# A change to a kernel

A Trainium2 kernel in Tile. Each change is traced through the code before it is run; then its result is given, and at the end why.

## The inputs

From the reference program:

~~~python
D_MODEL = 1024
BATCH = 1
SEQ = 512
DEPTH = 2
N_MIXERS = 2
N_A = (DEPTH + 1) // 2
N_B = DEPTH // 2
MLA_HEADS = 16
MLA_Q_RANK = 512
MLA_KV_RANK = 256
MLA_NOPE = 64
MLA_ROPE = 32
MLA_V = 64
MLA_IN = MLA_Q_RANK + MLA_KV_RANK + MLA_ROPE
DSA_HEADS = 16
DSA_KV_HEADS = 4
DSA_GROUP = DSA_HEADS // DSA_KV_HEADS
DSA_HEAD_DIM = 64
IDX_HEADS = 8
IDX_DIM = 64
TOPK_MAX = 256
DSA_IN = (DSA_HEADS * DSA_HEAD_DIM + 2 * DSA_KV_HEADS * DSA_HEAD_DIM
          + IDX_HEADS * IDX_DIM + IDX_DIM + IDX_HEADS)
MEM_LEN = 256
XA_HEADS = 4
XA_HEAD_DIM = D_MODEL // XA_HEADS
FFN_HIDDEN = -(-8 * D_MODEL // (3 * 256)) * 256
REL_BUCKETS = 32
REL_MAX_DIST = 128
Q_BLOCK = 128
ROPE_BASE = 10000.0
LN_EPS = 1e-5
RMS_EPS = 1e-6
ALPHA = (2 * DEPTH) ** 0.25
BETA = (8 * DEPTH) ** -0.25
kernel_name = "hybrid_mla_dsa_deepnorm_block"
gather_rows = jax.vmap(lambda table, idx: table[idx])
_drawn_inputs = setup_inputs
def setup_inputs(seed: int = 0) -> dict:
    key = jax.random.key(seed)
    ks = jax.random.split(key, 24)
    f32 = jnp.float32
    def w(k, shape, fan_in, scale=1.0):
        return jax.random.normal(k, shape, f32) * (fan_in ** -0.5) * scale
    x = jax.random.normal(ks[0], (BATCH, SEQ, D_MODEL), f32)
    mem = jax.random.normal(ks[1], (BATCH, MEM_LEN, D_MODEL), f32)
    offset = jax.random.randint(ks[2], (BATCH, 1), 0, 1024, dtype=jnp.int32)
    positions = (offset + jnp.arange(SEQ, dtype=jnp.int32)[None, :]).astype(jnp.int32)
    rel_bias = jax.random.normal(ks[3], (REL_BUCKETS, DSA_HEADS), f32) * 0.5
    return {
        "x": x,
        "mem": mem,
        "positions": positions,
        "rel_bias": rel_bias,
        "mla_w_in": w(ks[4], (N_A, D_MODEL, MLA_IN), D_MODEL),
        "mla_q_norm": 1.0 + 0.01 * jax.random.normal(ks[5], (N_A, MLA_Q_RANK), f32),
        "mla_w_uq": w(ks[6], (N_A, MLA_Q_RANK, MLA_HEADS * (MLA_NOPE + MLA_ROPE)), MLA_Q_RANK),
        "mla_kv_norm": 1.0 + 0.01 * jax.random.normal(ks[7], (N_A, MLA_KV_RANK), f32),
        "mla_w_ukv": w(ks[8], (N_A, MLA_KV_RANK, MLA_HEADS * (MLA_NOPE + MLA_V)), MLA_KV_RANK),
        "mla_w_o": w(ks[9], (N_A, MLA_HEADS * MLA_V, D_MODEL), MLA_HEADS * MLA_V, BETA),
        "dsa_w_in": w(ks[10], (N_B, D_MODEL, DSA_IN), D_MODEL),
        "dsa_w_o": w(ks[11], (N_B, DSA_HEADS * DSA_HEAD_DIM, D_MODEL), DSA_HEADS * DSA_HEAD_DIM, BETA),
        "xa_w_q": w(ks[12], (DEPTH, D_MODEL, D_MODEL), D_MODEL),
        "xa_w_kv": w(ks[13], (DEPTH, D_MODEL, 2 * D_MODEL), D_MODEL),
        "xa_w_o": w(ks[14], (DEPTH, D_MODEL, D_MODEL), D_MODEL, BETA),
        "ffn_w_in": w(ks[15], (DEPTH, D_MODEL, 2 * FFN_HIDDEN), D_MODEL),
        "ffn_w_down": w(ks[16], (DEPTH, FFN_HIDDEN, D_MODEL), FFN_HIDDEN, BETA),
        "ln_g": 1.0 + 0.01 * jax.random.normal(ks[17], (DEPTH, 3, D_MODEL), f32),
        "ln_b": 0.01 * jax.random.normal(ks[18], (DEPTH, 3, D_MODEL), f32),
    }
def setup_inputs(seed=0):
    import zlib
    import numpy as np
    out = dict(_drawn_inputs(seed))
    spreads = {}
    factors = {'mla_q_norm': 8.0, 'mla_kv_norm': 8.0}
    for name, (base, spread) in spreads.items():
        noise = np.random.default_rng([zlib.crc32(name.encode()), seed]).standard_normal(out[name].shape)
        drawn = base * np.exp(spread * noise) if base else spread * noise
        out[name] = __import__('jax').numpy.asarray(drawn.astype(out[name].dtype))
    for name, factor in factors.items():
        out[name] = (out[name] * factor).astype(out[name].dtype)
    return out
~~~

## The kernel

This version passes the check below. Parts that the changes do not touch are left out, as marked.

~~~python
import math
from contextlib import ExitStack
import numpy as np
import concourse.bass as bass
import concourse.tile as tile
from concourse import mybir
from concourse.masks import make_identity
from concourse._compat import with_exitstack
F32 = mybir.dt.float32
FR = mybir.dt.float32r
I32 = mybir.dt.int32
AF = mybir.ActivationFunctionType
ALU = mybir.AluOpType
AX = mybir.AxisListType
PSUM = bass.MemoryType.PSUM
DRAM = bass.MemoryType.DRAM
P = 128
S = 512
D = 1024
NT = S // P
NK = D // P
MEM = 256
FFN = 2816
NJ = FFN // P
FFN_GROUPS = ((0, 4), (4, 8), (8, 12), (12, 16), (16, 22))
NG = len(FFN_GROUPS) - 1
FS = FFN_GROUPS[NG][0] * P
ALPHA = 4.0 ** 0.25
LN_EPS = 1e-5
RMS_EPS = 1e-6
BIG = 2.0 ** 100
TOPK = 128
GW = 640
WARM = 8
INV_FREQ = [1.0, 0.5623413324356079, 0.3162277638912201, 0.17782793939113617,
# ... lines 36 to 38 left out
BUCKET_LO = [0, 1, 2, 3, 4, 5, 6, 7, 8, 9, 10, 11, 12, 13, 14, 15, 16, 19, 21, 24, 27, 31, 35, 40,
# ... lines 40 to 48 left out
    lo = np.array(BUCKET_LO, np.float32)
    hi = np.concatenate([lo[1:], [np.float32(3e38)]])
    lo[0] = -3e38
# ... lines 52 to 54 left out
    oh = ((d[None] >= lo[:, None]) & (d[None] < hi[:, None])).astype(np.float32)
    return c, oh
@with_exitstack
def tile_hybrid_mla_dsa_deepnorm_block(ctx: ExitStack, tc: tile.TileContext, A: dict, out: bass.AP):
    nc = tc.nc
    cp = ctx.enter_context(tc.tile_pool(name="cp", bufs=1))
    wp = ctx.enter_context(tc.tile_pool(name="wp", bufs=5))
    tp = ctx.enter_context(tc.tile_pool(name="tp", bufs=2))
    pp = ctx.enter_context(tc.tile_pool(name="pp", bufs=4, space=PSUM))
    dp = ctx.enter_context(tc.tile_pool(name="dp", bufs=1, space=DRAM))
    uid = [0]
    def nm(s):
        uid[0] += 1
        return f"{s}_{uid[0]}"
    def t2(dt=F32, shape=(P, 512)):
        return tp.tile(list(shape), dt, tag="t2", name=nm("t2"), bufs=37)
    def t8(dt=FR, shape=(P, 4, 512)):
        return tp.tile(list(shape), dt, tag="t8", name=nm("t8"), bufs=9)
    def small(n=1):
        return tp.tile([P, n], F32, tag="sm", name=nm("sm"), bufs=32)
    def bank(tag, shape=(P, 512)):
        return pp.tile(list(shape), F32, tag=tag, name=nm("ps"))
    def split(h, l, src, eng=None):
        nc.scalar.copy(h, src)
        (eng or nc.vector).tensor_tensor(l, src, h.bitcast(F32), op=ALU.subtract)
    def split_pe(h, l, ps):
        nc.scalar.copy(h, ps)
        nc.tensor.matmul(ps, identn, h, start=False, stop=True, skip_group_check=True)
        nc.scalar.copy(l, ps)
    def chunk(src, shape, eng=None):
        n = int(np.prod(shape[1:]))
        raw = wp.tile([P, 1024], F32, tag="raw", name=nm("raw"), bufs=4)
        nc.sync.dma_start(raw[:, :n], src)
        h = wp.tile([P, 1024], FR, tag="wh", name=nm("wh"))
        l = wp.tile([P, 1024], FR, tag="wl", name=nm("wl"))
        split(h[:, :n], l[:, :n], raw[:, :n], eng)
        if len(shape) == 2:
            return h[:, :n], l[:, :n]
        k = shape[1]
        return (h[:, :n].rearrange("p (k m) -> p k m", k=k), l[:, :n].rearrange("p (k m) -> p k m", k=k))
    def mm3(ps, st, mv, start, stop, more=False):
        nc.tensor.matmul(ps, st[0], mv[0], start=start, stop=False, skip_group_check=more)
        nc.tensor.matmul(ps, st[0], mv[1], start=False, stop=False, skip_group_check=more)
        nc.tensor.matmul(ps, st[1], mv[0], start=False, stop=stop, skip_group_check=more)
    ident = cp.tile([P, P], F32, name="ident")
    make_identity(nc, ident)
    warm = pp.tile([P, 512], F32, tag="b", name="warm")
    for _ in range(WARM):
        nc.tensor.matmul(warm[:, 0:P], ident, ident, start=True, stop=True)
    identr = cp.tile([P, P], FR, name="identr")
    nc.vector.tensor_copy(identr, ident)
    identn = cp.tile([P, P], FR, name="identn")
# ... lines 107 to 111 left out
    cst = cp.tile([P, 8], F32, name="cst")
    mhalf = cp.tile([P, 1], F32, name="mhalf")
    nc.gpsimd.memset(mhalf, -0.5)
    X = [None, None]
    def x_of(tt):
        return X[tt // 2][:, tt % 2]
    def load_x(src):
        for i in range(2):
            X[i] = t8(F32, (P, 2, D))
            nc.sync.dma_start(X[i], src[2 * P * i:2 * P * i + 2 * P, :].rearrange("(t p) d -> p t d", p=P))
    xsp = dp.tile([S, D], F32, name="xsp")
    scr = dp.tile([5, 16, P, GW], F32, name="scr")
    vscr = dp.tile([16, GW], F32, name="vscr")
    flag = cp.tile([1, 1], I32, name="flag")
    ones = cp.tile([P, 1], F32, name="ones")
    nc.gpsimd.memset(ones, 1.0)
    def hi_lo(src, rows, cols):
        res = []
        for op, arg in ((ALU.arith_shift_right, 16), (ALU.bitwise_and, 0xFFFF)):
            i_ = t2(I32)
            f_ = t2()
            nc.vector.tensor_scalar(i_[:rows, :cols], src, arg, None, op0=op)
            nc.vector.tensor_copy(f_[:rows, :cols], i_[:rows, :cols])
            res.append(f_)
        return res
    raw_x = [t8(F32) for _ in range(2)]
    raw_w = [wp.tile([P, 4, 256], F32, tag="raw", name=nm("raw"), bufs=4) for _ in range(2)]
# ... lines 139 to 147 left out
    NR, NC = 73, 7
    def general_bias():
# ... lines 150 to 170 left out
        with tc.If(r != 0):
            pk_, pq_ = t2(I32), tp.tile([P, NT], I32, tag="sm", name=nm("sm"), bufs=32)
# ... lines 173 to 216 left out
        for oh, (lo, hi) in zip(ohs, cols):
            nc.sync.dma_start(oh[0:32, 0:hi - lo], A["onehot"][:, lo:hi])
        yield
        for oh, (lo, hi) in zip(ohs, cols):
# ... lines 221 to 226 left out
    def bias_rows(h):
        dst = scr[0, h]
        nc.sync.dma_start(bass.AP(tensor=dst.tensor, offset=dst.offset, ap=[[GW + 1, P], [1, GW - 1]]),
                          vscr[h:h + 1, 0:GW - 1].broadcast_to((P, GW - 1)))
    def rstd_of(var, scale, eps):
        a = small()
        nc.gpsimd.tensor_scalar(a, var, scale, eps, op0=ALU.mult, op1=ALU.add)
        b = small()
        nc.gpsimd.tensor_tensor(b, a, mhalf, op=ALU.pow)
        return b
    def k_of(tiles, k):
        h, l = tiles[k // 4]
        return h[:, k % 4], l[:, k % 4]
    def load_ln(i, j):
        gb = t8(F32, (P, 2, D))
        nc.sync.dma_start(gb[:, 0], A["ln_g"][i, j:j + 1].broadcast_to((P, D)))
        nc.sync.dma_start(gb[:, 1], A["ln_b"][i, j:j + 1].broadcast_to((P, D)))
        return gb
    LASTS = (((0, 512), (512, 1024)), ((0, 704), (704, 1024)))
    TAIL = ((0, 256), (256, 512))
    class Norm:
        def __init__(self, gb, last=False, spill=False):
            self.gb, self.last, self.spill = gb, last, spill
            self.stats = {}
            self.XT = None if last else [(t8(), t8()) for _ in range(2)]
        def stat(self, tt, n, c0=0, c1=512):
            if tt not in self.stats:
                self.stats[tt] = small(24)
                self.ns = {**getattr(self, "ns", {}), tt: 0}
            i = self.ns[tt]
            self.ns[tt] += 1
            nc.vector.bn_stats(self.stats[tt][:, 6 * i:6 * i + 6], x_of(tt)[:, 512 * n + c0:512 * n + c1])
        def finish(self, tt):
# ... lines 260 to 288 left out
            if self.spill:
                nc.sync.dma_start(xsp[P * tt:P * tt + P, :], x_of(tt))
    def residual(ps, tt, n, first, c0=0, c1=512):
        x = x_of(tt)[:, 512 * n + c0:512 * n + c1]
        ps = ps[:, c0:c1]
        if first:
            nc.vector.scalar_tensor_tensor(x, x, ALPHA, ps, op0=ALU.mult, op1=ALU.add)
        else:
            nc.vector.tensor_tensor(x, x, ps, op=ALU.add)
    def out_proj(src, w, kc, norm, first):
        nk = 2 * kc
        for n in range(2):
            ws = [chunk(w(n, c), (P, 2, 512)) for c in range(kc)] if n else None
            if n == 0:
                ps = [bank("b") for _ in range(NT)]
                for c in range(kc):
                    wh, wl = chunk(w(n, c), (P, 2, 512))
                    for i in range(2):
                        k = 2 * c + i
                        sh, sl = src(k)
                        for tt in range(NT):
                            ts_ = slice(P * tt, P * tt + P)
                            mm3(ps[tt], (sh[:, ts_], sl[:, ts_]), (wh[:, i], wl[:, i]), k == 0, k == nk - 1)
                for tt in range(NT):
                    residual(ps[tt], tt, n, first)
                    if norm:
                        norm.stat(tt, n)
            else:
                for tt in range(NT):
                    ts_ = slice(P * tt, P * tt + P)
                    parts = TAIL if norm.last and tt == NT - 1 else ((0, 512),)
                    for c0, c1 in parts:
                        p1 = bank("b")
                        for k in range(nk):
                            sh, sl = src(k)
                            wh, wl = ws[k // 2]
                            mm3(p1[:, c0:c1], (sh[:, ts_], sl[:, ts_]), (wh[:, k % 2, c0:c1], wl[:, k % 2, c0:c1]), k == 0, k == nk - 1)
                        if tt and c0 == 0:
                            norm.finish(tt - 1)
                        residual(p1, tt, n, first, c0, c1)
                        norm.stat(tt, n, c0, c1)
                norm.finish(NT - 1)
    HALVES = ((0, 256), (256, 512))
    def proj(ps, w, XT, cols):
        for k in range(NK):
            xh, xl = k_of(XT, k)
            mm3(ps[:, cols[0]:cols[1]], (w[0][:, k], w[1][:, k]),
                (xh[:, cols[0]:cols[1]], xl[:, cols[0]:cols[1]]), k == 0, k == NK - 1)
    def proj_tiles(ws, XT, halves):
        pss = [bank("a") for _ in ws]
        if halves:
            for cols in HALVES:
                for ps, w in zip(pss, ws):
                    proj(ps, w, XT, cols)
        else:
            for ps, w in zip(pss, ws):
                proj(ps, w, XT, (0, 512))
        return pss
    class Softmax:
        def __init__(self, parts):
            self.parts = parts
            self.nb, self.sm = small(4), small(4)
        def exp(self, i, src, scale, in1=None):
            Sx, nb = self.parts[i], self.nb[:, i:i + 1]
            if in1 is not None:
                nc.vector.tensor_tensor_reduce(out=Sx, in0=src, in1=in1, op0=ALU.add, op1=ALU.min,
                                               scale=-scale, scalar=3e38, accum_out=nb)
                src, scale = Sx, -1.0
            else:
                nc.vector.tensor_reduce(nb, src, axis=AX.X, op=ALU.max)
                nc.vector.tensor_scalar(nb, nb, -scale, None, op0=ALU.mult)
            nc.scalar.activation(Sx, src, AF.Exp, bias=nb, scale=scale, accum_out=self.sm[:, i:i + 1])
        def bcast(self, dst):
            rc = small(4)
            nc.vector.reciprocal(rc, self.sm)
            nc.gpsimd.tensor_copy(dst, rc.unsqueeze(2).broadcast_to((P, 4, 64)))
            return self.parts
        def normalise(self):
            rc = small(4)
            nc.vector.reciprocal(rc, self.sm)
            for i, Sx in enumerate(self.parts):
                nc.vector.tensor_scalar(Sx, Sx, rc[:, i:i + 1], None, op0=ALU.mult)
            return self.parts
    def ts_of(tt):
        return slice(P * tt, P * tt + P)
    XT = [(t8(), t8()) for _ in range(2)]
# ... lines 375 to 377 left out
    def trig():
# ... lines 379 to 384 left out
        for _ in range(2):
# ... lines 386 to 390 left out
        MAGIC = 1.5 * 2.0 ** 23
# ... lines 392 to 410 left out
    TK, T0, T1 = t2(), t2(), t2()
# ... lines 412 to 414 left out
    for c in range(4):
        h, l = XT[c // 2]
        rx, rw = raw_x[c // 2], raw_w[c // 2]
        if c % 2 == 0:
            wh = wp.tile([P, 4, 256], FR, tag="wh", name=nm("wh"))
            wl = wp.tile([P, 4, 256], FR, tag="wl", name=nm("wl"))
        step = 1 if c == 0 else 2
# ... lines 422 to 443 left out
    steps = trig()
    def rms_t(ps, n, tt, g, dst):
        jk = t2()
        ss = small()
        nc.scalar.activation(jk[:, :n], ps[:, :n], AF.Square, accum_out=ss)
        rs = rstd_of(ss, 1.0 / n, RMS_EPS)
        cn = t2()
        nc.vector.scalar_tensor_tensor(cn[:, :n], ps[:, :n], rs, g, op0=ALU.mult, op1=ALU.mult)
        pt = bank("b", (P, 4, P))
        for k in range(n // P):
            nc.tensor.transpose(pt[:, k], cn[:, P * k:P * k + P], ident)
        ts_ = slice(P * tt, P * tt + P)
        split(dst[0][:, :, ts_], dst[1][:, :, ts_], pt[:, 0:n // P])
    MSC = 96.0 ** -0.5
    wts = {}
    V = {}
    OF = {}
# ... lines 461 to 469 left out
        ts_ = slice(P * kt, P * kt + P)
# ... lines 471 to 476 left out
        ps = bank("a")
# ... lines 478 to 506 left out
        pr, e = h // 2, h % 2
# ... lines 508 to 524 left out
        nc.vector.tensor_tensor(tq, pq, (T0, T1)[e], op=ALU.mult)
# ... lines 526 to 528 left out
    def mla_scores(h, q):
# ... lines 530 to 533 left out
        for qt in range(NT):
            n = P * (qt + 1)
            N = max(n, 256)
# ... lines 537 to 541 left out
    def mla_t(h, sx):
        pr, e = h // 2, h % 2
        if e == 0:
            OF[pr] = t2(), t2(F32, (P, 4, 2, 64))
        of, rb = OF[pr]
        Ss = sx.bcast(rb[:, :, e])
        PT = []
# ... lines 549 to 562 left out
        pr, e = h // 2, h % 2
        of, rb = OF[pr]
# ... lines 565 to 591 left out
    for h in range(16):
        PT = mla_t(h, Ss.pop(h))
# ... lines 594 to 606 left out
    def load_mem():
        m = []
        for c in range(2):
            raw = wp.tile([P, 4, 256], F32, tag="raw", name=nm("raw"), bufs=4)
            nc.sync.dma_start(raw, A["memT"][c])
            for i in range(2):
                h, l = t2(FR, (P, 2, 256)), t2(FR, (P, 2, 256))
                split(h, l, raw[:, 2 * i:2 * i + 2])
                m += [(h[:, 0], l[:, 0]), (h[:, 1], l[:, 1])]
        return m
    def xa_kv(i, hd, m):
        pk = bank("a", (P, 2, 256))
        for dt in range(2):
            wh, wl = chunk(A["xa_k"][i, 2 * hd + dt], (P, NK, P))
            for k in range(NK):
                mm3(pk[:, dt], (wh[:, k], wl[:, k]), m[k], k == 0, k == NK - 1)
        Kt = (t2(FR, (P, 2, 256)), t2(FR, (P, 2, 256)))
        split(Kt[0], Kt[1], pk)
        ws = [chunk(A["xa_v"][i, hd, c], (P, 4, 256)) for c in range(2)]
        pv = bank("a", (P, 2, 256))
        for mt in range(2):
            for k in range(NK):
                ms = slice(P * mt, P * mt + P)
                w = ws[k // 4]
                mm3(pv[:, mt], (m[k][0][:, ms], m[k][1][:, ms]), (w[0][:, k % 4], w[1][:, k % 4]), k == 0, k == NK - 1)
        Vt = (t2(FR, (P, 2, 256)), t2(FR, (P, 2, 256)))
        split(Vt[0], Vt[1], pv)
        return Kt, Vt
    def cross(i, XT, m, kv0):
        OT = []
        kvs = {0: kv0}
        def q_proj(hd):
            ws = [chunk(A["xa_q"][i, 2 * hd + dt], (P, NK, P)) for dt in range(2)]
            pq = proj_tiles(ws, XT, hd == 0)
            Q = []
            for dt in range(2):
                q = (t2(FR), t2(FR))
                split(q[0], q[1], pq[dt])
                Q.append(q)
            return Q
        def scores(hd, Q):
            Kt = kvs[hd][0]
            Sp = [t2(), t2()]
            sx = Softmax([Sp[qt // 2][:, 256 * (qt % 2):256 * (qt % 2) + 256] for qt in range(NT)])
            for qt in range(NT):
                ps = bank("b")
                ts_ = slice(P * qt, P * qt + P)
                for dt in range(2):
                    mm3(ps[:, 0:256], (Q[dt][0][:, ts_], Q[dt][1][:, ts_]), (Kt[0][:, dt], Kt[1][:, dt]), dt == 0, dt == 1)
                sx.exp(qt, ps[:, 0:256], 1.0 / 16.0)
            return sx
        def pv(hd, sx):
            Ss = sx.normalise()
            Vt = kvs[hd][1]
            PT = []
            for mb in range(2):
                pt = bank("a")
                for qt in range(NT):
                    nc.tensor.transpose(pt[:, P * qt:P * qt + P], Ss[qt][:, P * mb:P * mb + P], ident)
                p_ = (t2(FR), t2(FR))
                split(p_[0], p_[1], pt)
                PT.append(p_)
            for dt in range(2):
                po = bank("a")
                ds_ = slice(P * dt, P * dt + P)
                for mb in range(2):
                    mm3(po, (Vt[0][:, mb, ds_], Vt[1][:, mb, ds_]), PT[mb], mb == 0, mb == 1)
                o = (t2(FR), t2(FR))
                split(o[0], o[1], po)
                OT.append(o)
        Q = q_proj(0)
        for hd in range(4):
            Ss = scores(hd, Q)
            if hd < 3:
                Q = q_proj(hd + 1)
                kvs[hd + 1] = xa_kv(i, hd + 1, m)
            pv(hd, Ss)
        return OT
    def sp_operands(e, o):
        lo, hi = slice(0, 256), slice(256, 512)
        s12, s34 = t2(), t2()
        g = nc.gpsimd
        a11, oh, ol = t2(FR), t2(FR), t2(FR)
        split(a11[:, lo], a11[:, hi], e[:, lo])
        split(oh, ol, o)
        g.tensor_tensor(s12[:, lo], e[:, hi], o[:, hi], op=ALU.add)
        g.tensor_tensor(s12[:, hi], s12[:, lo], e[:, lo], op=ALU.subtract)
        g.tensor_tensor(s34[:, lo], e[:, lo], e[:, hi], op=ALU.subtract)
        g.tensor_tensor(s34[:, hi], o[:, lo], s12[:, hi], op=ALU.subtract)
        s12h, s12l, s34h, s34l = t2(FR), t2(FR), t2(FR), t2(FR)
        split(s12h, s12l, s12)
        split(s34h, s34l, s34)
        return {"A11": (a11[:, lo], a11[:, hi]), "A12": (oh[:, lo], ol[:, lo]), "A22": (oh[:, hi], ol[:, hi]),
                "S1": (s12h[:, lo], s12l[:, lo]), "S2": (s12h[:, hi], s12l[:, hi]),
                "S3": (s34h[:, lo], s34l[:, lo]), "S4": (s34h[:, hi], s34l[:, hi])}
    def sp_weights(src):
        r1, r2, r3 = t8(F32), t8(F32), t8(F32)
        nc.sync.dma_start(r1, src[:, 0:4])
        nc.sync.dma_start(r2, src[:, 4:8])
        def half(r, i):
            return r[:, 2 * i:2 * i + 2].rearrange("p a b -> p (a b)")
        B11, B12, B22, B21, T2, T3 = half(r1, 0), half(r1, 1), half(r2, 0), half(r2, 1), half(r3, 0), half(r3, 1)
        g = nc.gpsimd
        g.tensor_tensor(T3, B22, B12, op=ALU.subtract)
        g.tensor_tensor(B12, B12, B11, op=ALU.subtract)
        g.tensor_tensor(T2, B22, B12, op=ALU.subtract)
        return {"B11": B11, "T1": B12, "B22": B22, "B21": B21, "T2": T2, "T3": T3}
    def sp_steps(pairs, W, touched):
        c1, c2 = [bank("b"), bank("b")], [bank("b"), bank("b")]
        def radd(ps, tt, n):
            x = x_of(tt)[:, 512 * n:512 * n + 512]
            if (tt, n) in touched:
                nc.vector.tensor_tensor(x, x, ps, op=ALU.add)
            else:
                nc.vector.scalar_tensor_tensor(x, x, ALPHA, ps, op0=ALU.mult, op1=ALU.add)
                touched.add((tt, n))
        prods = (("A11", "B11", c1, True, (0, 0)), ("A12", "B21", c2, True, (0, 0)),
                 ("S2", "T2", c1, False, (0, 1)), ("S1", "T1", c2, True, (2, 1)),
                 ("S4", "B22", c2, False, (0, 1)), ("S3", "T3", c1, False, (2, 1)),
                 ("A22", "T4", c1, False, (2, 0)))
        for op, wn, ps, start, (t0, n) in prods:
            h = wp.tile([P, 1024], FR, tag="wh", name=nm("wh"))
            l = wp.tile([P, 1024], FR, tag="wl", name=nm("wl"))
            split(h, l, W[wn])
            if wn == "B21":
                nc.gpsimd.tensor_tensor(W["B21"], W["B21"], W["T2"], op=ALU.subtract)
                W["T4"] = W["B21"]
            yield
            for t in range(2):
                ts_ = slice(P * t, P * t + P)
                for i, pr in enumerate(pairs):
                    cs = slice(512 * i, 512 * i + 512)
                    mm3(ps[t], (pr[op][0][:, ts_], pr[op][1][:, ts_]), (h[:, cs], l[:, cs]),
                        start and i == 0, i == len(pairs) - 1, not start)
                radd(ps[t], t0 + t, n)
            yield
    def up_operands(XT):
        (b1h, b1l), (b2h, b2l) = XT
        lo, hi = slice(0, 256), slice(256, 512)
        ops = {"B11": [(b1h[:, k, lo], b1l[:, k, lo]) for k in range(4)],
               "B21": [(b2h[:, k, lo], b2l[:, k, lo]) for k in range(4)],
               "B22": [(b2h[:, k, hi], b2l[:, k, hi]) for k in range(4)],
               "T1": [], "T2": [], "T3": [], "T4": []}
        g = nc.gpsimd
        for kp in range(2):
            c1, c2 = slice(256 * kp, 256 * kp + 256), slice(512 + 256 * kp, 768 + 256 * kp)
            q = {n: t2(F32, (P, 2, 256)) for n in ("T1", "T2", "T3", "T4")}
            g.tensor_tensor(q["T1"], X[1][:, :, c1], X[0][:, :, c1], op=ALU.subtract)
            g.tensor_tensor(q["T3"], X[1][:, :, c2], X[1][:, :, c1], op=ALU.subtract)
            g.tensor_tensor(q["T2"], X[1][:, :, c2], q["T1"], op=ALU.subtract)
            g.tensor_tensor(q["T4"], X[0][:, :, c2], q["T2"], op=ALU.subtract)
            for n in ("T3", "T2", "T4", "T1"):
                pt = bank("b", (P, 2, 2, P))
                for k in range(2):
                    for tt in range(2):
                        nc.tensor.transpose(pt[:, k, tt], q[n][:, tt, P * k:P * k + P], ident)
                pt = pt.rearrange("p k t n -> p k (t n)")
                if n == "T1":
                    h, l = b1h[:, 2 * kp:2 * kp + 2, hi], b1l[:, 2 * kp:2 * kp + 2, hi]
                else:
                    h, l = t2(FR, (P, 2, 256)), t2(FR, (P, 2, 256))
                split(h, l, pt)
                ops[n] += [(h[:, k], l[:, k]) for k in range(2)]
        return ops
    def up_weights(src, W):
        r1, r2 = (wp.tile([P, 1024], F32, tag="raw", name=nm("raw"), bufs=4) for _ in range(2))
        lo, hi = slice(0, 512), slice(512, 1024)
        nc.sync.dma_start(r2, src[1])
        nc.sync.dma_start(r1, src[0])
        g = nc.gpsimd
        def km(a, c):
            return a[:, c].rearrange("p (k m) -> p k m", k=4)
        def both(r, names):
            h = wp.tile([P, 1024], FR, tag="wh", name=nm("wh"))
            l = wp.tile([P, 1024], FR, tag="wl", name=nm("wl"))
            split(h, l, r)
            for n, c in zip(names, (lo, hi)):
                W[n] = km(h, c), km(l, c)
        h, l = t2(FR), t2(FR)
        split(h, l, r2[:, hi])
        W["A22"] = km(h, lo), km(l, lo)
        g.tensor_tensor(r2[:, hi], r1[:, lo], r2[:, hi], op=ALU.add)
        g.tensor_tensor(r1[:, lo], r2[:, lo], r1[:, lo], op=ALU.subtract)
        yield
        both(r2, ("A11", "S1"))
        g.tensor_tensor(r2[:, lo], r2[:, hi], r2[:, lo], op=ALU.subtract)
        g.tensor_tensor(r2[:, hi], r1[:, hi], r2[:, lo], op=ALU.subtract)
        yield
        both(r2, ("S2", "S4"))
        yield
        both(r1, ("S3", "A12"))
        yield
    def up_block(W, prep, ops, steps):
        next(prep, None)
        pa, pc = bank("a"), bank("a")
        lo, hi = slice(0, 256), slice(256, 512)
        a, b, c = pa[:, lo], pc[:, hi], pc[:, lo]
        def prod(ps, w, x, start):
            for k in range(4):
                mm3(ps, (W[w][0][:, k], W[w][1][:, k]), ops[x][k], start and k == 0, k == 3, True)
        sg, t = t2(), t2()
        prod(a, "A11", "B11", True)
        nc.scalar.copy(sg[:, lo], a)
        prod(c, "S1", "T1", True)
        nc.scalar.copy(t[:, hi], c)
        next(steps, None)
        next(prep, None)
        prod(a, "S2", "T2", False)
        nc.scalar.copy(t[:, lo], a)
        prod(c, "S4", "B22", False)
        nc.vector.tensor_tensor(sg[:, hi], c, t[:, lo], op=ALU.add)
        next(steps, None)
        next(prep, None)
        prod(a, "S3", "T3", False)
        nc.vector.tensor_tensor(t[:, hi], a, t[:, hi], op=ALU.add)
        prod(b, "A12", "B21", True)
        nc.vector.tensor_tensor(sg[:, lo], b, sg[:, lo], op=ALU.add)
        next(steps, None)
        next(prep, None)
        nc.scalar.activation(sg, sg, AF.Silu)
        prod(a, "A22", "T4", False)
        nc.vector.tensor_tensor(sg[:, hi], t[:, hi], sg[:, hi], op=ALU.mult)
        nc.vector.tensor_tensor(sg[:, lo], a, sg[:, lo], op=ALU.mult)
        next(steps, None)
        return sg
    def ffn(i, XT, norm_of, between=None):
        touched = set()
        steps = iter(())
        def gate(pg, pu):
            sg = t2()
            nc.scalar.activation(sg, pg, AF.Silu)
            nc.vector.tensor_tensor(sg, pu, sg, op=ALU.mult)
            return sg
        def ahead(j):
            W = {}
            return W, up_weights(A["ffn_in"][i, j], W) if j < NJ else iter(())
        H = []
        for gi, (j0, j1) in enumerate(FFN_GROUPS):
            last = gi == len(FFN_GROUPS) - 1
            if between:
                next(between, None)
            pairs = []
            if not last:
                W = sp_weights(A["ffn_dg"][i, gi])
            for j in range(j0, j1, 2):
                if j == 0:
                    pss = proj_tiles([chunk(A["ffn_in"][i, jj, gu], (P, NK, P)) for jj in (j, j + 1) for gu in range(2)],
                                     XT, True)
                    W2, prep = ahead(2)
                    ops = up_operands(XT)
                    eo = [gate(pss[2 * jj], pss[2 * jj + 1]) for jj in range(2)]
                else:
                    eo = []
                    for jj in (j, j + 1):
                        now, (W2, prep) = (W2, prep), ahead(jj + 1)
                        for _ in now[1]:
                            pass
                        eo.append(up_block(now[0], prep, ops, steps))
                if last:
                    for sg in eo:
                        hh = (t2(FR), t2(FR))
                        split(hh[0], hh[1], sg)
                        H.append(hh)
                else:
                    pairs.append(sp_operands(*eo))
            if not last:
                steps = sp_steps(pairs, W, touched)
        norm = norm_of()
        out_proj(lambda k: H[k], lambda n, c: A["ffn_dl"][i, n, c], len(H) // 2, norm, False)
        return norm
    mem = load_mem()
    norm = Norm(load_ln(0, 0))
    out_proj(lambda k: OTs[k], lambda n, c: A["mla_o"][n, c], 4, norm, True)
    kv0 = xa_kv(0, 0, mem)
    OT = cross(0, norm.XT, mem, kv0)
    norm = Norm(load_ln(0, 1))
    out_proj(lambda k: OT[k], lambda n, c: A["xa_o"][0, n, c], 4, norm, True)
    norm = ffn(0, norm.XT, lambda: Norm(load_ln(0, 2), spill=True), general_bias())
    r = nc.values_load(flag[0:1, 0:1], engines=(mybir.EngineType.SP,), min_val=0, max_val=1)
    XT = norm.XT
    def stack_q(ps, QA, QB):
        nc.scalar.copy(QA[0:64], ps[0:64])
        nc.scalar.copy(QB[64:128], ps[64:128])
        nc.vector.tensor_tensor(QA[64:128], ps[0:64], QA[0:64].bitcast(F32), op=ALU.subtract)
        nc.vector.tensor_tensor(QB[0:64], ps[64:128], QB[64:128].bitcast(F32), op=ALU.subtract)
    def stack_q_pool(ps, QA, QB):
        f = t2()
        nc.scalar.copy(f, ps)
        nc.scalar.copy(QA[0:64], ps[0:64])
        nc.scalar.copy(QB[64:128], ps[64:128])
        nc.gpsimd.tensor_tensor(QA[64:128], f[0:64], QA[0:64].bitcast(F32), op=ALU.subtract)
        nc.gpsimd.tensor_tensor(QB[0:64], f[64:128], QB[64:128].bitcast(F32), op=ALU.subtract)
    wvs = [chunk(A["w_vi"][:, 264 * k0:264 * k1], (P, k1 - k0, 264)) for k0, k1 in ((0, 3), (3, 6), (6, 8))]
    VD = t8(FR, (P, 4, 4, P))
    wi = cp.tile([P, NT, 8], F32, name="wi")
    for tt in range(NT):
        pv = bank("a")
        ts_ = slice(P * tt, P * tt + P)
        for k in range(NK):
            xh, xl = k_of(XT, k)
            w = wvs[k // 3]
            mm3(pv[:, 0:264], (xh[:, ts_], xl[:, ts_]), (w[0][:, k % 3], w[1][:, k % 3]), k == 0, k == NK - 1)
        pv4 = pv[:, 0:256].rearrange("p (g d) -> p g d", g=4)
        split(VD[:, tt, :, 0:64], VD[:, tt, :, 64:128], pv4)
        nc.vector.tensor_scalar(wi[:, tt], pv[:, 256:264], 8.0 ** -0.5, None, op0=ALU.mult)
    (pk,) = proj_tiles([chunk(A["w_ki"], (P, NK, P))], XT, False)
    KIA, KIB = t2(FR), t2(FR)
    split(KIA, KIB, pk)
    masks = [None] + [t2() for _ in range(1, NT)]
    for j in range(4):
        (pq,) = proj_tiles([chunk(A["w_qi"][j], (P, NK, P))], XT, False)
        qi = (t2(FR), t2(FR))
        stack_q(pq, qi[0], qi[1])
        for qt in range(1, NT):
            n = P * (qt + 1)
            ts_ = slice(P * qt, P * qt + P)
            acc = masks[qt]
            for e in range(2):
# ... lines 925 to 942 left out
    MK = t8()
    nc.vector.tensor_copy(MK[:, 0, 0:256], mk0f[:, 0:256])
    masks[0] = MK[:, 0]
    def topk(qt, its):
        n = P * (qt + 1)
        acc = masks[qt]
        for it in its:
            m8 = tp.tile([P, 8], F32, tag="m8", name=nm("m8"), bufs=4)
            nc.vector.max(out=m8, in_=acc[:, :n])
            nc.vector.match_replace(out=acc[:, :n], in_to_replace=m8, in_values=acc[:, :n], imm_value=-3e38)
        if its[-1] < TOPK // 8 - 1:
            return
        mk = MK[:, qt]
        nc.vector.tensor_scalar(mk[:, :n], acc[:, :n], -2e38, -BIG, op0=ALU.is_gt, op1=ALU.mult)
        masks[qt] = mk
    todo = [(qt, [i]) for qt in range(1, NT) for i in range(TOPK // 8)]
    NTK, NTI = 5, 1
    KA, KB = [], []
    for j in range(2):
        for _ in range(2):
# ... lines 963 to 975 left out
    Q = []
    for j in range(8):
        for _ in range(min(NTK, len(todo))):
# ... lines 979 to 989 left out
    def dsa_scores(qt, g):
        n = P * (qt + 1)
        N = max(n, 256)
        ts_ = slice(P * qt, P * qt + P)
# ... lines 994 to 1005 left out
    def dsa_t(qt, g, sx):
        rb = t2(F32, (P, 4, 64))
        Ss = sx.bcast(rb)
        PT = []
# ... lines 1010 to 1020 left out
    def dsa_pv(qt, g, rb, PT):
        ts_ = slice(P * qt, P * qt + P)
# ... lines 1023 to 1028 left out
        OF = t2(F32, (P, 2, P))
# ... lines 1030 to 1041 left out
    LA = 12
    Ss, PT = {}, {}
    def run_s(i):
        if i < 16:
            Ss[i] = dsa_scores(*items[i])
    def run_t(i):
        PT[i] = dsa_t(*items[i], Ss.pop(i))
# ... lines 1049 to 1057 left out
        for _ in range(NTI):
# ... lines 1059 to 1065 left out
    OT = cross(1, norm.XT, mem, kv0)
# ... lines 1067 to 1069 left out
def _fm(w):
    k, m = w.shape
    return w.reshape(k // P, P, m // P, P).transpose(2, 1, 0, 3).reshape(m // P, P, k)
def _tm(w, kk, n):
    k, m = w.shape
    return w.reshape(k // (P * kk), kk, P, m // n, n).transpose(3, 0, 2, 1, 4).reshape(m // n, k // (P * kk), P, kk * n)
def _quarters(w):
    w = w.reshape(NG, 2, 2, P, 2, 512)
    q = [w[:, :, a, :, b].transpose(0, 2, 1, 3) for a, b in ((0, 0), (0, 1), (1, 1), (1, 0))]
    return np.concatenate(q, 2)
def layout(inputs):
    I = {k: np.asarray(v) for k, v in inputs.items()}
# ... lines 1082 to 1127 left out
def kernel(**inputs):
# ... lines 1129 to 1133 left out
    A = {k: nc.dram_tensor(f"in_{k}_dram", v.shape, mybir.dt.from_np(v.dtype), kind="ExternalInput").ap()
         for k, v in f.items()}
    out = nc.dram_tensor("out_0_dram", (S, D), F32, kind="ExternalOutput").ap()
# ... lines 1137 to 1141 left out
~~~

## The check

Each version is built for the chip and then run in the instruction-level simulator with its race detector on. The run must end, and the outputs must be finite and agree with the reference within bounds. A version can fail by a data race, a semaphore race, a deadlock, NaN or inf, wrong values, a read of memory that it has not written, or a refusal by the build. The simulator fills memory that was never written with NaN and refuses most reads of bytes that still belong to an earlier tile. Tile gives a tile its slot at its first write; tiles of one tag take their slots in the order in which the code first writes them, while other ready work may be reordered; a deadlock over slots is found when the kernel is built.

## Change 1, to the kernel above

~~~diff
--- before.py
+++ after.py
@@ -682,23 +682,33 @@
                 kvs[hd + 1] = xa_kv(i, hd + 1, m)
             pv(hd, Ss)
         return OT
-    def sp_operands(e, o):
+    def sp_operands(e, o, ops):
         lo, hi = slice(0, 256), slice(256, 512)
-        s12, s34 = t2(), t2()
         g = nc.gpsimd
         a11, oh, ol = t2(FR), t2(FR), t2(FR)
         split(a11[:, lo], a11[:, hi], e[:, lo])
         split(oh, ol, o)
+        ops.update(A11=(a11[:, lo], a11[:, hi]), A12=(oh[:, lo], ol[:, lo]), A22=(oh[:, hi], ol[:, hi]))
+        yield
+        s12, s34 = t2(), t2()
         g.tensor_tensor(s12[:, lo], e[:, hi], o[:, hi], op=ALU.add)
         g.tensor_tensor(s12[:, hi], s12[:, lo], e[:, lo], op=ALU.subtract)
         g.tensor_tensor(s34[:, lo], e[:, lo], e[:, hi], op=ALU.subtract)
         g.tensor_tensor(s34[:, hi], o[:, lo], s12[:, hi], op=ALU.subtract)
+        yield
         s12h, s12l, s34h, s34l = t2(FR), t2(FR), t2(FR), t2(FR)
         split(s12h, s12l, s12)
         split(s34h, s34l, s34)
-        return {"A11": (a11[:, lo], a11[:, hi]), "A12": (oh[:, lo], ol[:, lo]), "A22": (oh[:, hi], ol[:, hi]),
-                "S1": (s12h[:, lo], s12l[:, lo]), "S2": (s12h[:, hi], s12l[:, hi]),
-                "S3": (s34h[:, lo], s34l[:, lo]), "S4": (s34h[:, hi], s34l[:, hi])}
+        ops.update(S1=(s12h[:, lo], s12l[:, lo]), S2=(s12h[:, hi], s12l[:, hi]),
+                   S3=(s34h[:, lo], s34l[:, lo]), S4=(s34h[:, hi], s34l[:, hi]))
+        yield
+    def h_operands(sgs):
+        for sg in sgs:
+            hh = (t2(FR), t2(FR))
+            split(hh[0], hh[1], sg)
+            H_of[0].append(hh)
+        yield
+    H_of = [None]
     def sp_weights(src):
         r1, r2, r3 = t8(F32), t8(F32), t8(F32)
         nc.sync.dma_start(r1, src[:, 0:4])
@@ -706,13 +716,19 @@
         def half(r, i):
             return r[:, 2 * i:2 * i + 2].rearrange("p a b -> p (a b)")
         B11, B12, B22, B21, T2, T3 = half(r1, 0), half(r1, 1), half(r2, 0), half(r2, 1), half(r3, 0), half(r3, 1)
-        g = nc.gpsimd
-        g.tensor_tensor(T3, B22, B12, op=ALU.subtract)
-        g.tensor_tensor(B12, B12, B11, op=ALU.subtract)
-        g.tensor_tensor(T2, B22, B12, op=ALU.subtract)
-        return {"B11": B11, "T1": B12, "B22": B22, "B21": B21, "T2": T2, "T3": T3}
+        def sums():
+            g = nc.gpsimd
+            g.tensor_tensor(T3, B22, B12, op=ALU.subtract)
+            yield
+            g.tensor_tensor(B12, B12, B11, op=ALU.subtract)
+            yield
+            g.tensor_tensor(T2, B22, B12, op=ALU.subtract)
+            yield
+            g.tensor_tensor(B21, B21, T2, op=ALU.subtract)
+            yield
+        return {"B11": B11, "T1": B12, "B22": B22, "B21": B21, "T2": T2, "T3": T3, "T4": B21}, sums()
     def sp_steps(pairs, W, touched):
-        c1, c2 = [bank("b"), bank("b")], [bank("b"), bank("b")]
+        cs_ = {}
         def radd(ps, tt, n):
             x = x_of(tt)[:, 512 * n:512 * n + 512]
             if (tt, n) in touched:
@@ -720,26 +736,29 @@
             else:
                 nc.vector.scalar_tensor_tensor(x, x, ALPHA, ps, op0=ALU.mult, op1=ALU.add)
                 touched.add((tt, n))
-        prods = (("A11", "B11", c1, True, (0, 0)), ("A12", "B21", c2, True, (0, 0)),
-                 ("S2", "T2", c1, False, (0, 1)), ("S1", "T1", c2, True, (2, 1)),
-                 ("S4", "B22", c2, False, (0, 1)), ("S3", "T3", c1, False, (2, 1)),
-                 ("A22", "T4", c1, False, (2, 0)))
-        for op, wn, ps, start, (t0, n) in prods:
-            h = wp.tile([P, 1024], FR, tag="wh", name=nm("wh"))
-            l = wp.tile([P, 1024], FR, tag="wl", name=nm("wl"))
-            split(h, l, W[wn])
-            if wn == "B21":
-                nc.gpsimd.tensor_tensor(W["B21"], W["B21"], W["T2"], op=ALU.subtract)
-                W["T4"] = W["B21"]
-            yield
-            for t in range(2):
-                ts_ = slice(P * t, P * t + P)
-                for i, pr in enumerate(pairs):
-                    cs = slice(512 * i, 512 * i + 512)
-                    mm3(ps[t], (pr[op][0][:, ts_], pr[op][1][:, ts_]), (h[:, cs], l[:, cs]),
-                        start and i == 0, i == len(pairs) - 1, not start)
-                radd(ps[t], t0 + t, n)
-            yield
+        def step(op, wn, c, start, t0, n):
+            hl = []
+            def weights():
+                h = wp.tile([P, 1024], FR, tag="wh", name=nm("wh"))
+                l = wp.tile([P, 1024], FR, tag="wl", name=nm("wl"))
+                split(h, l, W[wn])
+                hl.append((h, l))
+            def product():
+                if not cs_:
+                    cs_.update({q: [bank("b"), bank("b")] for q in (1, 2)})
+                h, l = hl[0]
+                for t in range(2):
+                    ts_ = slice(P * t, P * t + P)
+                    for i, pr in enumerate(pairs):
+                        cs = slice(512 * i, 512 * i + 512)
+                        mm3(cs_[c][t], (pr[op][0][:, ts_], pr[op][1][:, ts_]), (h[:, cs], l[:, cs]),
+                            start and i == 0, i == len(pairs) - 1, not start)
+                    radd(cs_[c][t], t0 + t, n)
+            return weights, product
+        return [step(*a) for a in (("A11", "B11", 1, True, 0, 0), ("A12", "B21", 2, True, 0, 0),
+                                   ("S2", "T2", 1, False, 0, 1), ("S1", "T1", 2, True, 2, 1),
+                                   ("S4", "B22", 2, False, 0, 1), ("S3", "T3", 1, False, 2, 1),
+                                   ("A22", "T4", 1, False, 2, 0))]
     def up_operands(XT):
         (b1h, b1l), (b2h, b2l) = XT
         lo, hi = slice(0, 256), slice(256, 512)
@@ -768,11 +787,14 @@
                 split(h, l, pt)
                 ops[n] += [(h[:, k], l[:, k]) for k in range(2)]
         return ops
-    def up_weights(src, W):
+    def up_loads(src):
         r1, r2 = (wp.tile([P, 1024], F32, tag="raw", name=nm("raw"), bufs=4) for _ in range(2))
-        lo, hi = slice(0, 512), slice(512, 1024)
         nc.sync.dma_start(r2, src[1])
         nc.sync.dma_start(r1, src[0])
+        return r1, r2
+    def up_weights(raws, W):
+        r1, r2 = raws
+        lo, hi = slice(0, 512), slice(512, 1024)
         g = nc.gpsimd
         def km(a, c):
             return a[:, c].rearrange("p (k m) -> p k m", k=4)
@@ -789,6 +811,7 @@
         g.tensor_tensor(r1[:, lo], r2[:, lo], r1[:, lo], op=ALU.subtract)
         yield
         both(r2, ("A11", "S1"))
+        yield
         g.tensor_tensor(r2[:, lo], r2[:, hi], r2[:, lo], op=ALU.subtract)
         g.tensor_tensor(r2[:, hi], r1[:, hi], r2[:, lo], op=ALU.subtract)
         yield
@@ -796,42 +819,10 @@
         yield
         both(r1, ("S3", "A12"))
         yield
-    def up_block(W, prep, ops, steps):
-        next(prep, None)
-        pa, pc = bank("a"), bank("a")
+    def ffn(i, XT, norm_of, between=iter(())):
+        touched = set()
+        H_of[0] = []
         lo, hi = slice(0, 256), slice(256, 512)
-        a, b, c = pa[:, lo], pc[:, hi], pc[:, lo]
-        def prod(ps, w, x, start):
-            for k in range(4):
-                mm3(ps, (W[w][0][:, k], W[w][1][:, k]), ops[x][k], start and k == 0, k == 3, True)
-        sg, t = t2(), t2()
-        prod(a, "A11", "B11", True)
-        nc.scalar.copy(sg[:, lo], a)
-        prod(c, "S1", "T1", True)
-        nc.scalar.copy(t[:, hi], c)
-        next(steps, None)
-        next(prep, None)
-        prod(a, "S2", "T2", False)
-        nc.scalar.copy(t[:, lo], a)
-        prod(c, "S4", "B22", False)
-        nc.vector.tensor_tensor(sg[:, hi], c, t[:, lo], op=ALU.add)
-        next(steps, None)
-        next(prep, None)
-        prod(a, "S3", "T3", False)
-        nc.vector.tensor_tensor(t[:, hi], a, t[:, hi], op=ALU.add)
-        prod(b, "A12", "B21", True)
-        nc.vector.tensor_tensor(sg[:, lo], b, sg[:, lo], op=ALU.add)
-        next(steps, None)
-        next(prep, None)
-        nc.scalar.activation(sg, sg, AF.Silu)
-        prod(a, "A22", "T4", False)
-        nc.vector.tensor_tensor(sg[:, hi], t[:, hi], sg[:, hi], op=ALU.mult)
-        nc.vector.tensor_tensor(sg[:, lo], a, sg[:, lo], op=ALU.mult)
-        next(steps, None)
-        return sg
-    def ffn(i, XT, norm_of, between=None):
-        touched = set()
-        steps = iter(())
         def gate(pg, pu):
             sg = t2()
             nc.scalar.activation(sg, pg, AF.Silu)
@@ -839,38 +830,97 @@
             return sg
         def ahead(j):
             W = {}
-            return W, up_weights(A["ffn_in"][i, j], W) if j < NJ else iter(())
-        H = []
-        for gi, (j0, j1) in enumerate(FFN_GROUPS):
-            last = gi == len(FFN_GROUPS) - 1
-            if between:
-                next(between, None)
-            pairs = []
-            if not last:
-                W = sp_weights(A["ffn_dg"][i, gi])
-            for j in range(j0, j1, 2):
-                if j == 0:
-                    pss = proj_tiles([chunk(A["ffn_in"][i, jj, gu], (P, NK, P)) for jj in (j, j + 1) for gu in range(2)],
-                                     XT, True)
-                    W2, prep = ahead(2)
-                    ops = up_operands(XT)
-                    eo = [gate(pss[2 * jj], pss[2 * jj + 1]) for jj in range(2)]
-                else:
-                    eo = []
-                    for jj in (j, j + 1):
-                        now, (W2, prep) = (W2, prep), ahead(jj + 1)
-                        for _ in now[1]:
-                            pass
-                        eo.append(up_block(now[0], prep, ops, steps))
-                if last:
-                    for sg in eo:
-                        hh = (t2(FR), t2(FR))
-                        split(hh[0], hh[1], sg)
-                        H.append(hh)
-                else:
-                    pairs.append(sp_operands(*eo))
-            if not last:
-                steps = sp_steps(pairs, W, touched)
+            return (W, up_weights(raws.pop(j), W)) if j < NJ else (W, iter(()))
+        raws = {}
+        for _ in range(2):
+            next(between, None)
+        pss = proj_tiles([chunk(A["ffn_in"][i, jj, gu], (P, NK, P)) for jj in (0, 1) for gu in range(2)], XT, True)
+        for j in (2, 3):
+            raws[j] = up_loads(A["ffn_in"][i, j])
+        ops = up_operands(XT)
+        next(between, None)
+        eo = [gate(pss[2 * jj], pss[2 * jj + 1]) for jj in range(2)]
+        W, prep = ahead(2)
+        for _ in prep:
+            pass
+        group = {j0: gi for gi, (j0, j1) in enumerate(FFN_GROUPS)}
+        queue, ready, pairs, post, sums = [], [], [], iter(()), iter(())
+        pairs = [{}]
+        post = sp_operands(*eo, pairs[0])
+        Wd, dsums = sp_weights(A["ffn_dg"][i, 0])
+        eo = []
+        next(between, None)
+        ordered = ExitStack()
+        ordered.enter_context(tc.manual_schedule(engines={mybir.EngineType.PE, mybir.EngineType.DVE,
+                                                          mybir.EngineType.Activation, mybir.EngineType.Pool}))
+        def weights():
+            if queue:
+                w, p = queue.pop(0)
+                w()
+                ready.append(p)
+        def product():
+            if ready:
+                ready.pop(0)()
+        for j in range(2, NJ):
+            first = False
+            if j in group:
+                gi, first = group[j], True
+                queue += sp_steps(pairs, Wd, touched)
+                sums, pairs = dsums, []
+            if j + 2 < NJ:
+                raws[j + 2] = up_loads(A["ffn_in"][i, j + 2])
+            Wn, prep = ahead(j + 1)
+            pa, pc = bank("a"), bank("a")
+            a, b, c = pa[:, lo], pc[:, hi], pc[:, lo]
+            def prod(ps, w, x, start):
+                for k in range(4):
+                    mm3(ps, (W[w][0][:, k], W[w][1][:, k]), ops[x][k], start and k == 0, k == 3, True)
+            sg, t = t2(), t2()
+            next(prep, None)
+            next(sums, None)
+            if first and gi < NG:
+                Wd, dsums = sp_weights(A["ffn_dg"][i, gi])
+            prod(a, "A11", "B11", True)
+            nc.scalar.copy(sg[:, lo], a)
+            weights()
+            prod(c, "S1", "T1", True)
+            nc.scalar.copy(t[:, hi], c)
+            next(prep, None)
+            prod(a, "S2", "T2", False)
+            nc.scalar.copy(t[:, lo], a)
+            prod(c, "S4", "B22", False)
+            nc.vector.tensor_tensor(sg[:, hi], c, t[:, lo], op=ALU.add)
+            next(prep, None)
+            weights()
+            next(post, None)
+            product()
+            next(post, None)
+            if first:
+                next(sums, None)
+                next(sums, None)
+            prod(a, "S3", "T3", False)
+            nc.vector.tensor_tensor(t[:, hi], a, t[:, hi], op=ALU.add)
+            prod(b, "A12", "B21", True)
+            nc.vector.tensor_tensor(sg[:, lo], b, sg[:, lo], op=ALU.add)
+            next(prep, None)
+            nc.scalar.activation(sg, sg, AF.Silu)
+            prod(a, "A22", "T4", False)
+            nc.vector.tensor_tensor(sg[:, hi], t[:, hi], sg[:, hi], op=ALU.mult)
+            nc.vector.tensor_tensor(sg[:, lo], a, sg[:, lo], op=ALU.mult)
+            next(post, None)
+            product()
+            next(prep, None)
+            eo.append(sg)
+            W = Wn
+            if j >= FFN_GROUPS[NG][0]:
+                post, eo = h_operands(eo), []
+            elif j % 2:
+                pairs.append({})
+                post, eo = sp_operands(*eo, pairs[-1]), []
+        for _ in post:
+            pass
+        ordered.close()
+        H = H_of[0]
         norm = norm_of()
         out_proj(lambda k: H[k], lambda n, c: A["ffn_dl"][i, n, c], len(H) // 2, norm, False)
         return norm
~~~

### Trace

1. The diff in order.
 - `sp_operands` becomes a generator with three yields. It fills a dict `ops` with the same nine t2 tiles.
 - `h_operands` and `H_of` are new: two t2 tiles per gate result.
 - `sp_weights` puts its Pool sums into a generator, `T3`, `T1`, `T2`, `T4`, over three t8 tiles.
 - `sp_steps` returns seven `(weights, product)` pairs. Each uses one wh and one wl tile, and four "b" banks are shared per group.
 - `up_loads` is split out of `up_weights` (tag raw, 4 slots), and `up_weights` gains one yield.
 - `up_block` is inlined into `ffn`. PE, DVE, Activation and Pool run under `tc.manual_schedule`. `between` is advanced four times instead of up to five.

2. `up_weights` trips. Its yields come after the A22/first sums, after A11/S1, after the second sums, after S2/S4 and after S3/A12, so there are five. A loop trip calls `next(prep, None)` before A11, after the S1 copy, after S4, after the A12 sum and at the end: five. So `W = Wn` holds all seven names when the next trip starts. For j = 2 the loop `for _ in prep: pass` fills `W`. At j = 21, `ahead(22)` gives `iter(())` and `W` is not used again. Closed.

3. Can `raws` miss a key or a slot? Before the loop come `raws[2]` and `raws[3]`. Trip j loads j+2 and pops j+1: j=2 loads 4 and pops 3, j=19 loads 21, j=20 pops 21. Four slots hold j+1 and j+2, since the tiles of j were consumed by the previous trip's `prep`. Closed by `if j + 2 < NJ`.

4. Sums against weights, group 0 at j=4. The first `next(sums)` makes T3 = B22 − B12 before B12 changes. `weights()` splits B11, the second splits B21, and both extra `next(sums)` make T1 and then T2 = B22 − T1. At j=5 the leading `next(sums)` does `B21 -= T2`, after B21 was split, then T2 and T1 are split. At j=6 B22 and T3 are split, at j=7 T4. Every read follows its write, with the old values of T3, T1, T2 and T4. The last group starts at j=16 and its steps end at j=19, before 21. Closed.

5. Operands against products. `sp_steps(pairs, ...)` at j=4 captures a list whose second dict is still empty. `next(post, None)` comes before the first `product()` and sets A11, A12 and A22. The third comes before the second `product()`, which uses A12. S2 and S1 are products of j=5. So no KeyError. `ready` holds two entries before its first pop. Each pop follows its own `weights()`, so `hl[0]` exists.

6. PSUM. `cs_` takes four "b" tiles on the first product, and the previous group's last product is at j=7, before j=8. The start flags and the order of the seven products equal the old tuple, including the restart of c2 at S1, which comes after both `radd` reads of the A12 product. Tag "a" has two tiles per trip in four slots. In `pc`, `b` starts with clearing while `c` in the other half is complete. By the Trainium skill's PSUM page a `first_mm` clears bits over the bank but not data, so the finished `c` survives. `a` sits in the other bank, so A22 still accumulates. Closed.

7. wh/wl, five slots, engines in code order. Entering a trip, three are live. w1 makes four, A11/S1 of the next trip makes five. S1's product has released the first by w2. S2/S4 frees the second for the new S2/S4. w1's product and S3/A12 free more before the last `both`. Each release is earlier in code than the write that needs it. No cycle.

8. t8, nine slots: XT 4, X 2, weights 3. The next group's `r1`, `r2` loads are written in code at j=4 while the old tiles live. Old r1 is last read at j=5, r3 at j=6, r2 at j=7. The new r3 is first written at j=8. The waiting DMAs are on SP, which is not in the ordered set, so raw loads can pass them. Pool needs the new tiles only at j=8. Closed.

9. t2, 37 slots, the tight tag. `ops` holds 12 (T2, T3, T4; T1 goes into b1h). At j=4: pair0 7, A22 of 4 and 5 make 4, sg2, sg3, sg4 and t make 4, pair1's first three: 18. Sum 30. If the eight tiles of `mem` were also alive the sum is 38. PE could first finish A11 and release two, but at j=5 the count would be 20 + 12 + A22 of 5 and 6 (4) + sg4 = 37. Then sg5's copy would wait for PE while PE's S2 waits for that copy: a deadlock.

10. Is `mem` alive in `ffn(0)`? `cross(1, norm.XT, mem, kv0)` uses the name, but lines 1049 to 1065 are left out and may load it again. The old body gives a test. With `mem` alive it has 20 + 14 + A22 of 4 = 36 before block 4, then two A22 tiles, sg and t. Only the two A11 tiles come free early. t would wait on S2/S1 products, whose wh tiles would queue behind five live ones (S2/S4 and S3/A12 of block 4, three of block 5). The old version would itself stall, yet it passes. So the eight tiles are most likely not held there, and the budget is 25 above `ops`.

11. Other trips at 25: j=6 has 8 of the old pairs, A22 4, sg 3, t, the new pair's first three and its `s12` and `s34`, 21. j=16 repeats 18. At j=18, `H` 4 to 6 with `ops` 12, pairs 8 and temporaries stays near 31. Fits.

12. `general_bias` is partly left out. Four advances run all of its work if it has at most four yields and nothing follows the fourth. The four calls all lie before the ordered region, which keeps its `tc.If` outside it. The count cannot be settled on these lines. For a call without `between`, the default is an empty iterator.

13. Pool operands in the new generators are all SBUF t2, t8 or raw tiles; PSUM is read only by Activation and DVE, as the Trainium skill's PSUM page requires. `radd` writes X after `up_operands` has read it in code, a dependence Tile tracks.

14. Weighing: no value changes, no name is read early, and wh, raw, t8 and bank counts close. The riskiest access is the t2 write `nc.scalar.copy(sg[:, lo], a)` at j=5 under fixed order, closed only by the inference in step 10. Next is the unseen yield count. The forecast is a pass, with deadlock as the main alternative.

Verdict before the run: it passes the check (chance of passing: 69 in 100).

### Result

The version passed the check.

## Why change 1 passed

A near version deadlocked:

~~~text
DeadlockException: Deadlock detected!
Tile t8_1093_5103 (needed by I-5106, InstDMACopy from kernel.py::715) is waiting for a slot of tag 't8' of pool 'tp' (bufs=9); all of that tag's slots are held by t8_1052_4832, t8_1053_4833, t8_1092_5102, t8_656_2520, t8_657_2522, t8_934_4126, t8_935_4127, t8_936_4128, t8_937_4129.
Tile raw_1127_5293 (needed by I-5294, InstDMACopy from kernel.py::792) is waiting for a slot of tag 'raw' of pool 'wp' (bufs=4); all of that tag's slots are held by raw_1078_4981, raw_1079_4982, raw_1095_5107, raw_1096_5108.
If the tiles on a line above must be live at the same time, raise bufs= for their tag or give some of them another tag.
[cut]
~~~

From that version to this one:

~~~diff
--- before.py
+++ after.py
@@ -820,5 +820,5 @@
         both(r1, ("S3", "A12"))
         yield
-    def ffn(i, XT, norm_of, between=None):
+    def ffn(i, XT, norm_of, between=iter(())):
         touched = set()
         H_of[0] = []
@@ -833,8 +833,11 @@
             return (W, up_weights(raws.pop(j), W)) if j < NJ else (W, iter(()))
         raws = {}
+        for _ in range(2):
+            next(between, None)
         pss = proj_tiles([chunk(A["ffn_in"][i, jj, gu], (P, NK, P)) for jj in (0, 1) for gu in range(2)], XT, True)
         for j in (2, 3):
             raws[j] = up_loads(A["ffn_in"][i, j])
         ops = up_operands(XT)
+        next(between, None)
         eo = [gate(pss[2 * jj], pss[2 * jj + 1]) for jj in range(2)]
         W, prep = ahead(2)
@@ -847,4 +850,5 @@
         Wd, dsums = sp_weights(A["ffn_dg"][i, 0])
         eo = []
+        next(between, None)
         ordered = ExitStack()
         ordered.enter_context(tc.manual_schedule(engines={mybir.EngineType.PE, mybir.EngineType.DVE,
@@ -862,10 +866,6 @@
             if j in group:
                 gi, first = group[j], True
-                if between:
-                    next(between, None)
                 queue += sp_steps(pairs, Wd, touched)
                 sums, pairs = dsums, []
-                if gi < NG:
-                    Wd, dsums = sp_weights(A["ffn_dg"][i, gi])
             if j + 2 < NJ:
                 raws[j + 2] = up_loads(A["ffn_in"][i, j + 2])
@@ -879,4 +879,6 @@
             next(prep, None)
             next(sums, None)
+            if first and gi < NG:
+                Wd, dsums = sp_weights(A["ffn_dg"][i, gi])
             prod(a, "A11", "B11", True)
             nc.scalar.copy(sg[:, lo], a)
~~~

The place most easily broken is the `t8` tag with nine slots. `sp_weights` writes `r1` and `r2` at once by DMA, but `r3` gets its slot only at its first write: the first step of `sums()`, `g.tensor_tensor(T3, B22, B12, op=ALU.subtract)`. Slots of one tag go out in the code order of first writes.

The near version called `sp_weights` for the next group right after `sums, pairs = dsums, []`, before any `next(sums, None)`. Its message fits: `t8_1093_5103`, likely the new `r2`, waits. The holders are likely XT (four), X (two), the old `r1` and `r2` (`t8_1052_4832`, `t8_1053_4833`) and the new `r1` (`t8_1092_5102`). `t8_1054`, the old `r3`, is not among them. The new `r1` had taken the ninth slot, so `sums()` could not start and the old `r1` and `r2` were never released. The raw line is likely a consequence of that stall.

Here `next(sums, None)` stands before `if first and gi < NG:`. The old `r3` takes the ninth slot, Pool and the products go on, and the new loads wait for tiles that do get released. The rule is the stated one on first writes; the order comes from the code.

On a chip. No chip run of this version is shown, and a pass in the simulator leaves that open.

The trace in hindsight. Step 8 decided it, but only partly. It counted 4 + 2 + 3 = 9 and rightly put the new `r3` write at j=8, but it took the old `r3` as already holding a slot. It did not name the `next(sums, None)` before the new loads, which makes that so.

Step 11 is false in "`H` 4 to 6" at j=18: two tiles come from j=16 and two from j=17, so it is 2 to 4. Step 1 is inexact in "the same nine t2 tiles": `sp_operands` uses nine, but `ops` holds views of seven, since `s12` and `s34` are only temporaries; step 9 counts the seven.

Step 10 was a guess from the old code about `mem`, and step 12 rested on the left-out lines of `general_bias`. The pass shows that the t2 slots suffice and that four advances of `between` do not spoil the values.

To carry over. When sums that first write a tile are deferred into a generator, check that this first write stands in the code before the next group's loads of the same tag, as well as that the live tiles fit.
